# Block order of the attention heads and the table that places projections between score blocks in the second layer

A Trainium2 kernel in Tile, reviewed for correctness before it was run.

## The reference

~~~python
import math
import jax, jax.numpy as jnp
from jax import lax
import numpy as np
D_MODEL = 1024
BATCH = 1
SEQ = 1024
DEPTH = 2
N_MIXERS = 2
N_CONV_LAYERS = (DEPTH + 1) // 2
N_ATTN_LAYERS = DEPTH // 2
WIDTH = D_MODEL
N_PROJ = 4
CONV_K = 3
N_DIFF_HEADS = 8
HEAD_DIM = 64
V_DIM = 2 * HEAD_DIM
N_MAPS = 2 * N_DIFF_HEADS
NUM_BUCKETS = 32
MAX_EXACT = NUM_BUCKETS // 2
REL_MAX_DIST = 128
Q_BLOCK = 128
RMS_EPS = 1e-6
kernel_name = "hybrid_shortconv_diffattn_trunk"
def rmsnorm(x, g):
    xf = x.astype(jnp.float32)
    y = xf * lax.rsqrt(jnp.mean(xf * xf, axis=-1, keepdims=True) + RMS_EPS)
    return (y * g.astype(jnp.float32)).astype(x.dtype)
def t5_causal_bucket(dist):
    d_safe = jnp.maximum(dist, 1).astype(jnp.float32)
    large = MAX_EXACT + (jnp.log(d_safe / MAX_EXACT) / math.log(REL_MAX_DIST / MAX_EXACT)
                         * (NUM_BUCKETS - MAX_EXACT)).astype(jnp.int32)
    large = jnp.minimum(large, NUM_BUCKETS - 1)
    return jnp.where(dist < MAX_EXACT, dist, large)
def lambda_init_for(layer_idx):
    return 0.8 - 0.6 * math.exp(-0.3 * layer_idx)
def short_conv_mixer(h, w_in, w_out, conv_w):
    s = h.shape[1]
    proj = h @ w_in
    b_gate, c_gate, u, z = jnp.split(proj, N_PROJ, axis=-1)
    v = c_gate * u
    vp = jnp.pad(v, ((0, 0), (CONV_K - 1, 0), (0, 0)))
    conv = (vp[:, 0:s] * conv_w[:, 0] + vp[:, 1:s + 1] * conv_w[:, 1]
            + vp[:, 2:s + 2] * conv_w[:, 2])
    y = b_gate * conv * jax.nn.silu(z)
    return y @ w_out
def diff_attn_mixer(h, w_in, w_out, lq1, lk1, lq2, lk2, subln_g, bias_dist, lambda_init):
    bsz, s = h.shape[0], h.shape[1]
    proj = h @ w_in
    q, k, v, z = jnp.split(proj, N_PROJ, axis=-1)
    q = q.reshape(bsz, s, N_MAPS, HEAD_DIM)
    k = k.reshape(bsz, s, N_MAPS, HEAD_DIM)
    v = v.reshape(bsz, s, N_DIFF_HEADS, V_DIM)
    lam = (jnp.exp(jnp.sum(lq1.astype(jnp.float32) * lk1.astype(jnp.float32)))
           - jnp.exp(jnp.sum(lq2.astype(jnp.float32) * lk2.astype(jnp.float32)))
           + lambda_init)
    scale = HEAD_DIM ** -0.5
    n_blk = s // Q_BLOCK
    q_blocks = q.reshape(bsz, n_blk, Q_BLOCK, N_MAPS, HEAD_DIM).transpose(1, 0, 2, 3, 4)
    k_pos = jnp.arange(s, dtype=jnp.int32)
    def block(args):
        q_blk, blk_idx = args
        q_pos = blk_idx * Q_BLOCK + jnp.arange(Q_BLOCK, dtype=jnp.int32)
        logits = jnp.einsum('bqhd,bkhd->bhqk', q_blk, k,
                            preferred_element_type=jnp.float32) * scale
        dist = q_pos[:, None] - k_pos[None, :]
        bias = bias_dist[:, jnp.maximum(dist, 0)].astype(jnp.float32)
        logits = jnp.where(dist[None, None] >= 0, logits + bias[None], -jnp.inf)
        p = jax.nn.softmax(logits, axis=-1).reshape(bsz, N_DIFF_HEADS, 2, Q_BLOCK, s)
        a = p[:, :, 0] - lam * p[:, :, 1]
        o = jnp.einsum('bhqk,bkhe->bqhe', a.astype(v.dtype), v)
        return rmsnorm(o, subln_g) * (1.0 - lambda_init)
    o = lax.map(block, (q_blocks, jnp.arange(n_blk, dtype=jnp.int32)))
    o = o.transpose(1, 0, 2, 3, 4).reshape(bsz, s, N_DIFF_HEADS * V_DIM)
    return (o * jax.nn.silu(z)) @ w_out
def setup_inputs(seed: int = 0) -> dict:
    key = jax.random.key(seed)
    ks = jax.random.split(key, 13)
    f32 = jnp.float32
    x = jax.random.normal(ks[0], (BATCH, SEQ, D_MODEL), f32)
    norm_g = 1.0 + 0.02 * jax.random.normal(ks[1], (DEPTH, D_MODEL), f32)
    w_in = jax.random.normal(ks[2], (DEPTH, D_MODEL, N_PROJ * WIDTH), f32) * D_MODEL ** -0.5
    w_out = jax.random.normal(ks[3], (DEPTH, WIDTH, D_MODEL), f32) * WIDTH ** -0.5
    conv_w = jax.random.normal(ks[4], (N_CONV_LAYERS, WIDTH, CONV_K), f32) * CONV_K ** -0.5
    lambda_q1 = 0.1 * jax.random.normal(ks[5], (N_ATTN_LAYERS, HEAD_DIM), f32)
    lambda_k1 = 0.1 * jax.random.normal(ks[6], (N_ATTN_LAYERS, HEAD_DIM), f32)
    lambda_q2 = 0.1 * jax.random.normal(ks[7], (N_ATTN_LAYERS, HEAD_DIM), f32)
    lambda_k2 = 0.1 * jax.random.normal(ks[8], (N_ATTN_LAYERS, HEAD_DIM), f32)
    subln_g = 1.0 + 0.02 * jax.random.normal(ks[9], (N_ATTN_LAYERS, V_DIM), f32)
    rel_bias = 0.5 * jax.random.normal(ks[10], (NUM_BUCKETS, N_MAPS), f32)
    final_g = 1.0 + 0.02 * jax.random.normal(ks[11], (D_MODEL,), f32)
    return {"x": x, "norm_g": norm_g, "w_in": w_in, "w_out": w_out, "conv_w": conv_w,
            "lambda_q1": lambda_q1, "lambda_k1": lambda_k1, "lambda_q2": lambda_q2,
            "lambda_k2": lambda_k2, "subln_g": subln_g, "rel_bias": rel_bias,
            "final_g": final_g}
def reference(x, norm_g, w_in, w_out, conv_w, lambda_q1, lambda_k1, lambda_q2, lambda_k2,
              subln_g, rel_bias, final_g):
    s = x.shape[1]
    bias_dist = rel_bias[t5_causal_bucket(jnp.arange(s, dtype=jnp.int32))].T
    for i in range(DEPTH):
        h = rmsnorm(x, norm_g[i])
        j = i // N_MIXERS
        if i % N_MIXERS == 0:
            out = short_conv_mixer(h, w_in[i], w_out[i], conv_w[j])
        else:
            out = diff_attn_mixer(h, w_in[i], w_out[i], lambda_q1[j], lambda_k1[j],
                                  lambda_q2[j], lambda_k2[j], subln_g[j], bias_dist,
                                  lambda_init_for(i))
        x = x + out
    return rmsnorm(x, final_g)
_drawn_inputs = setup_inputs
def setup_inputs(seed=0):
    import zlib
    import numpy as np
    out = dict(_drawn_inputs(seed))
    spreads = {}
    factors = {'lambda_q1': 64.0,
     'lambda_q2': 3.051,
     'lambda_k2': 4.731,
     'subln_g': 21.768,
     'final_g': 8.003}
    for name, (base, spread) in spreads.items():
        noise = np.random.default_rng([zlib.crc32(name.encode()), seed]).standard_normal(out[name].shape)
        drawn = base * np.exp(spread * noise) if base else spread * noise
        out[name] = __import__('jax').numpy.asarray(drawn.astype(out[name].dtype))
    for name, factor in factors.items():
        out[name] = (out[name] * factor).astype(out[name].dtype)
    return out
~~~

## The kernel before

This version deadlocked:

~~~text
DeadlockException: Deadlock detected!
Tile yr_8652 (needed by I-8653, InstDMACopy from kernel.py::552) is waiting for a slot of tag 'k1' of pool 'sl' (bufs=1); all of that tag's slots are held by kt_7036.
Tile yr_8659 (needed by I-8660, InstDMACopy from kernel.py::552) is waiting for a slot of tag 'q2' of pool 'sl' (bufs=1); all of that tag's slots are held by qt_7522.
Tile qt_7868 (needed by I-7874, InstActivation from kernel.py::371) is waiting for a slot of tag 'q1' of pool 'sl' (bufs=1); all of that tag's slots are held by qt_7521.
Tile zr_7931 (needed by I-7932, InstTensorTensor from kernel.py::336) is waiting for a slot of tag 'tq' of pool 'sm' (bufs=1); all of that tag's slots are held by tq_7869.
Tile wr_8796 (needed by I-8797, InstDMACopy from kernel.py::91) is waiting for a slot of tag 'wr' (without tag= or offset=, a tile's tag is its name) of pool 'wp' (bufs=1); all of that tag's slots are held by wr_8685.
Tile wh_8687 (needed by I-8689, InstActivation from kernel.py::98) is waiting for a slot of tag 'wh' (without tag= or offset=, a tile's tag is its name) of pool 'wp' (bufs=2); all of that tag's slots are held by wh_8125, wh_8347.
Tile o_8171 (needed by I-8172, InstTensorScalarPtr from kernel.py::491) is waiting for a slot of tag 'z1' of pool 'sl' (bufs=1); all of that tag's slots are held by o_7282.
[cut]
~~~

~~~python
import math
from contextlib import ExitStack
import numpy as np
import concourse.bass as bass
import concourse.tile as tile
from concourse import mybir
from concourse._compat import with_exitstack
from concourse.masks import make_identity
F32 = mybir.dt.float32
F32R = mybir.dt.float32r
F16 = mybir.dt.float16
BF16 = mybir.dt.bfloat16
I32 = mybir.dt.int32
AF = mybir.ActivationFunctionType
ALU = mybir.AluOpType
AX = mybir.AxisListType.X
PSUM = bass.MemoryType.PSUM
DRAM = bass.MemoryType.DRAM
P = 128
D = 1024
S = 1024
KC = D // P
NH = 8
HD = 64
NMAPS = 16
NBUCK = 32
EPS = 1e-6
LAM_INIT = 0.8 - 0.6 * math.exp(-0.3)
MASK = -3.0e38
STRIP = 384
class Ring:
    def __init__(self, pool, tags):
        self.pool, self.tags, self.n = pool, tags, 0
    def tile(self, shape, dtype, name):
        tag = self.tags[self.n % len(self.tags)]
        self.n += 1
        return self.pool.tile(shape, dtype, tag=tag, name=name)
@with_exitstack
def trunk(ctx: ExitStack, tc: tile.TileContext, a: dict, out: bass.AP):
    nc = tc.nc
    V, A, G, T = nc.vector, nc.scalar, nc.gpsimd, nc.tensor
    dma = nc.sync.dma_start
    def f(t):
        return t.bitcast(F32)
    const = ctx.enter_context(tc.tile_pool(name="const", bufs=1))
    xp = ctx.enter_context(tc.tile_pool(name="xp", bufs=KC))
    wp = ctx.enter_context(tc.tile_pool(name="wp", bufs=1))
    sl = ctx.enter_context(tc.tile_pool(name="sl", bufs=1))
    sm = ctx.enter_context(tc.tile_pool(name="sm", bufs=1))
    dram = ctx.enter_context(tc.tile_pool(name="dram", bufs=1, space=DRAM))
    psm = ctx.enter_context(tc.tile_pool(name="psm", bufs=3, space=PSUM))
    pss = ctx.enter_context(tc.tile_pool(name="pss", bufs=2, space=PSUM))
    psa = ctx.enter_context(tc.tile_pool(name="psa", bufs=1, space=PSUM))
    WARM = 10
    def ring(name, n):
        return Ring(sl, [f"{name}{i}" for i in range(n)])
    r_k, r_q, r_v, r_z = ring("k", 4), ring("q", 5), ring("v", 4), ring("z", 2)
    r_p1, r_p2, r_w = ring("pa", 5), ring("pb", 3), ring("w", 1)
    y_tags = r_k.tags + r_q.tags + r_v.tags + r_p2.tags
    free = r_z.tags + r_p1.tags + r_w.tags
    g_sb = const.tile([P, 2, KC], F32, name="g_sb")
    dma(out=g_sb, in_=a["norm_g"])
    ident = const.tile([P, P], F32, name="ident")
    ones_r = const.tile([P, P], F32R, name="ones_r")
    ones = f(ones_r)
    ones16 = const.tile([P, 1], BF16, name="ones16")
    neghalf = const.tile([P, KC], F32, name="neghalf")
    cw = const.tile([P, KC, 3], F32, name="cw")
    fg = const.tile([P, KC], F32, name="fg")
    gsub = const.tile([P, 1], F32, name="gsub")
    rcol = const.tile([P, KC], F32, name="rcol")
    r_bc = const.tile([P, S], F32, name="r_bc")
    def constants():
        make_identity(nc, ident)
        V.memset(neghalf, 1.0)
        V.tensor_copy(out=ones_r, in_=neghalf[:, 0:1].to_broadcast([P, P]))
        V.memset(ones16, 1.0)
        V.memset(neghalf, -0.5)
        dma(out=cw, in_=a["conv_w"])
        V.tensor_scalar(out=cw, in0=cw, scalar1=0.5, scalar2=None, op0=ALU.mult)
        dma(out=fg, in_=a["final_g"])
        dma(out=gsub, in_=a["subln_g"])
        V.tensor_scalar(out=gsub, in0=gsub, scalar1=0.5 * (1.0 - LAM_INIT), scalar2=None, op0=ALU.mult)
    zero = sl.tile([P, 512], F16, tag=free[0], name="zero")
    V.memset(zero, 0.0)
    warm = psa.tile([P, 512], F32, tag="av", name="warm")
    for i in range(WARM):
        T.matmul(warm, lhsT=zero[:, :P], rhs=zero, start=True, stop=True)
    def unit(src, dst=None, raw=None, gain=None):
        wr = wp.tile([P, D], F32, tag="wr", bufs=1, name="wr") if raw is None else raw
        dma(out=wr, in_=src)
        wh, wl = dst or [wp.tile([P, D], F32R, tag=t, bufs=2, name=t) for t in ("wh", "wl")]
        with tc.high_priority():
            if gain is None:
                A.activation(out=wh, in_=wr, func=AF.Copy)
                G.tensor_tensor(out=wl, in0=wr, in1=f(wh), op=ALU.subtract)
            else:
                A.activation(out=wh, in_=wr, func=AF.Copy, scale=gain)
                V.scalar_tensor_tensor(out=wl, in0=wr, scalar=gain, in1=f(wh), op0=ALU.mult, op1=ALU.subtract)
        return wh, wl
    def mm3(ps, wh, wl, rh, rl, ranges, ks=range(KC)):
        for k in ks:
            s = slice(k * P, (k + 1) * P)
            for w, r in ((wh, rh), (wh, rl), (wl, rh)):
                for o, t, n in ranges:
                    T.matmul(ps[:, o:o + n], lhsT=w[:, s], rhs=r[k][:, t:t + n],
                             start=(k == 0 and r is rh and w is wh), stop=(k == KC - 1 and w is wl))
    HALF = (slice(0, 512), slice(512, 1024))
    FULL = ((0, 0, 512), (512, 512, 512))
    def new_x():
        xh = [xp.tile([P, S], F32R, tag="xh", name=f"xh{k}") for k in range(KC)]
        xl = [xp.tile([P, S], F32R, tag="xl", name=f"xl{k}") for k in range(KC)]
        return xh, xl
    def bf16_parts(sq, r1, r2, engs):
        def upper(t):
            return t.bitcast(BF16).rearrange("p (n two) -> p n two", two=2)[:, :, 1]
        engs[0].tensor_tensor(out=r1, in0=sq, in1=upper(sq), op=ALU.subtract)
        engs[1].tensor_tensor(out=r2, in0=r1, in1=upper(r1), op=ALU.subtract)
        return upper(sq), upper(r1), r2
    def col_sums(parts, n):
        cps = psa.tile([P, 512], F32, tag="av", name="cps")
        one = ones[:, 0:1] if parts[0].dtype == F32 else ones16
        for b in range(n):
            for i, part in enumerate(parts):
                T.matmul(cps[:, b:b + 1], lhsT=part[:, b * P:(b + 1) * P], rhs=one,
                         start=(i == 0), stop=(i == len(parts) - 1))
        return cps[:, :n]
    def norm_cols(sqs, n, rdst, tmp=None):
        if tmp:
            for sq in sqs[1:]:
                V.tensor_tensor(out=sqs[0], in0=sqs[0], in1=sq, op=ALU.add)
            sqs = bf16_parts(sqs[0], *tmp, (V, V))
        cps = col_sums(sqs, n)
        ms = const.tile([P, KC], F32, tag="ms", bufs=1, name="ms")
        V.tensor_scalar(out=ms[:, :n], in0=cps, scalar1=1.0 / D, scalar2=EPS, op0=ALU.mult, op1=ALU.add)
        G.tensor_tensor(out=rdst, in0=ms[:, :n], in1=neghalf[:, :n], op=ALU.pow)
    def spread(r, tiles, eng):
        n = r.shape[-1]
        rh = const.tile([P, 2, 4], F32R, tag="rh", bufs=2, name="rh")
        rh, rl = rh[:, 0, :n], rh[:, 1, :n]
        eng.tensor_copy(out=rh, in_=r)
        eng.tensor_tensor(out=rl, in0=r, in1=f(rh), op=ALU.subtract)
        for src, dg in zip((rh, rl), tiles):
            eng.tensor_tensor(out=dg, in0=ident.unsqueeze(1).to_broadcast([P, n, P]),
                              in1=f(src).unsqueeze(2).to_broadcast([P, n, P]), op=ALU.mult)
    def rows(tiles, n, at=None):
        pool, tag = at or (psa, "av")
        bps = pool.tile([P, 512], F32, tag=tag, name="bps")
        for i, dg in enumerate(tiles):
            T.matmul(bps[:, :n * P], lhsT=ones_r, rhs=dg.rearrange("p a b -> p (a b)"), start=(i == 0), stop=(i == 1))
        return bps[:, :n * P]
    def norm_rows(rsrc, dst, n, tags):
        for b0 in range(0, n, 4):
            nb = min(4, n - b0)
            dgs = sl.tile([P, 2, nb, P], F32R, tag=tags[b0 // 4 % len(tags)], name="dg")
            dgs = dgs[:, 0], dgs[:, 1]
            spread(rsrc[:, b0:b0 + nb], dgs, V)
            bps = rows(dgs, nb, (psm, "mm") if b0 else None)
            if dst is not None:
                A.activation(out=dst[:, b0 * P:(b0 + nb) * P], in_=bps, func=AF.Copy)
        return bps
    x2d = dram.tile([KC, P, S], F32, name="x2d")
    rrd = dram.tile([NH, 2, 512], F32, name="rrd")
    yd = dram.tile([NH, 2, P, 512], F32, name="yd")
    stripd = dram.tile([NMAPS, STRIP], F32, name="stripd")
    t_r2, t_acc, t_sq, t_v, t_xr, t_t = free[0], free[1], free[2], free[3], free[4:6], free[6:8]
    r_xr, r_t = Ring(sl, t_xr), Ring(sl, t_t)
    xh, xl = new_x()
    w3 = [(sl.tile([P, D], F32R, tag=y_tags[7 + 3 * u], name="w3h"),
           sl.tile([P, D], F32R, tag=y_tags[8 + 3 * u], name="w3l"),
           sl.tile([P, D], F32, tag=y_tags[9 + 3 * u], name="w3r")) for u in range(3)]
    ps3 = [[(pss.tile([P, 1024], F32, tag="sc", name="big"), FULL)],
           [(pss.tile([P, 1024], F32, tag="sc", name="big"), FULL)],
           [(psm.tile([P, 512], F32, tag="mm", name="mm"), ((0, 0, 512),)),
            (psm.tile([P, 512], F32, tag="mm", name="mm"), ((0, 512, 512),))]]
    acc = sl.tile([P, S], F32, tag=t_acc, name="acc")
    xrs = {}
    def pieces(k):
        return HALF if k == 0 else (slice(0, S),)
    def load_x(k):
        xrs[k] = r_xr.tile([P, S], F32, name="xr")
        for s in pieces(k):
            dma(out=xrs[k][:, s], in_=a["xT"][k][:, s])
    def split_x(k):
        xr = xrs.pop(k)
        for s in pieces(k):
            V.tensor_scalar(out=xh[k][:, s], in0=xr[:, s], scalar1=g_sb[:, 0, k:k + 1], scalar2=None, op0=ALU.mult)
            V.scalar_tensor_tensor(out=xl[k][:, s], in0=xr[:, s], scalar=g_sb[:, 0, k:k + 1], in1=f(xh[k])[:, s],
                                   op0=ALU.mult, op1=ALU.subtract)
        if k == 0:
            A.activation(out=acc, in_=xr, func=AF.Square)
            return
        sq = sl.tile([P, S], F32, tag=t_sq, name="sq")
        A.activation(out=sq, in_=xr, func=AF.Square)
        G.tensor_tensor(out=acc, in0=acc, in1=sq, op=ALU.add)
    for k2 in range(0, KC, 2):
        s2 = slice(k2 * P, (k2 + 2) * P)
        for u, (wh, wl, wr) in enumerate(w3):
            dma(out=wr[:, s2], in_=a["w_in0"][u][:, s2])
            if u == 0:
                load_x(k2)
        load_x(k2 + 1)
        for u, (wh, wl, wr) in enumerate(w3):
            A.activation(out=wh[:, s2], in_=wr[:, s2], func=AF.Copy)
            G.tensor_tensor(out=wl[:, s2], in0=wr[:, s2], in1=f(wh)[:, s2], op=ALU.subtract)
        for k in (k2, k2 + 1):
            split_x(k)
            for (wh, wl, _), pts in zip(w3, ps3):
                for pt, rng in pts:
                    mm3(pt, wh, wl, xh, xl, rng, ks=(k,))
        if k2 == 0:
            constants()
    with tc.high_priority(offset=100):
        norm_cols([acc], KC, rcol, (r_xr.tile([P, S], F32, name="r1"), r_xr.tile([P, S], BF16, name="r2")))
        norm_rows(rcol, r_bc, KC, [t_acc, t_xr[0]])
    r2 = sl.tile([P, S], F32, tag=t_r2, name="r2")
    V.tensor_tensor(out=r2, in0=r_bc, in1=r_bc, op=ALU.mult)
    yh = [sl.tile([P, S], F32R, tag=y_tags[2 * k], name=f"yh{k}") for k in range(KC)]
    yl = [sl.tile([P, S], F32R, tag=y_tags[2 * k + 1], name=f"yl{k}") for k in range(KC)]
    for c in range(KC):
        ps = {}
        for gi, gname in enumerate("cuzb"):
            if c == 0 and gi < 3:
                ps[gname] = [pt[:, o:o + 512] for pt, rng in ps3[gi] for o, _, _ in rng]
            else:
                wh, wl = unit(a["w_in0"][4 * c + gi])
                pt = pss.tile([P, 1024], F32, tag="sc", name="big")
                mm3(pt, wh, wl, xh, xl, FULL)
                ps[gname] = [pt[:, s] for s in HALF]
            if gname == "c":
                crs = []
                for i, s in enumerate(HALF):
                    cr = sm.tile([P, 512], F32, tag="hi", bufs=2, name="cr")
                    if c == 0:
                        A.activation(out=cr, in_=ps["c"][i], func=AF.Copy)
                    else:
                        V.tensor_tensor(out=cr, in0=ps["c"][i], in1=r2[:, s], op=ALU.mult)
                    crs.append(cr)
            elif gname == "u":
                v = sl.tile([P, S], F32, tag=t_v, name="v")
                for i, s in enumerate(HALF):
                    V.tensor_tensor(out=v[:, s], in0=ps["u"][i], in1=crs[i], op=ALU.mult)
                if c == 0:
                    V.tensor_tensor(out=v, in0=v, in1=r2, op=ALU.mult)
                t = r_t.tile([P, S], F32, name="t")
                G.tensor_scalar(out=t, in0=v, scalar1=cw[:, c, 2:3], scalar2=0.0, op0=ALU.mult, op1=ALU.add)
                for j in (1, 2):
                    V.scalar_tensor_tensor(out=t[:, j:], in0=v[:, :S - j], scalar=cw[:, c, 2 - j:3 - j],
                                           in1=t[:, j:], op0=ALU.mult, op1=ALU.add)
            elif gname == "z":
                zs = []
                for i, s in enumerate(HALF):
                    zr = sm.tile([P, 512], F32, tag="lo", bufs=2, name="zr")
                    V.tensor_tensor(out=zr, in0=ps["z"][i], in1=r_bc[:, s], op=ALU.mult)
                    th = sm.tile([P, 512], F32, tag=("dgh", "dgl")[i], name="th")
                    A.activation(out=th, in_=zr, func=AF.Tanh, scale=0.5)
                    V.scalar_tensor_tensor(out=th, in0=th, scalar=1.0, in1=zr, op0=ALU.add, op1=ALU.mult)
                    G.tensor_tensor(out=th, in0=th, in1=r_bc[:, s], op=ALU.mult)
                    zs.append(th)
                for i, s in enumerate(HALF):
                    G.tensor_tensor(out=t[:, s], in0=t[:, s], in1=zs[i], op=ALU.mult)
            else:
                for i, s in enumerate(HALF):
                    V.tensor_tensor(out=t[:, s], in0=ps["b"][i], in1=t[:, s], op=ALU.mult)
                A.activation(out=yh[c], in_=t, func=AF.Copy)
                V.tensor_tensor(out=yl[c], in0=t, in1=f(yh[c]), op=ALU.subtract)
    rb = sl.tile([NBUCK, NMAPS], F32, tag=t_r2, name="rb")
    dma(out=rb, in_=a["rel_bias"])
    oh = sl.tile([NBUCK, 256], F32, tag=t_sq, name="oh")
    dma(out=oh, in_=a["onehot"])
    bias_ps = psa.tile([P, 512], F32, tag="av", name="bias_ps")
    T.matmul(bias_ps[:NMAPS, :256], lhsT=rb, rhs=oh, start=True, stop=True)
    strip = sl.tile([NMAPS, STRIP], F32, tag=t_v, name="strip")
    V.memset(strip[:, :P - 1], MASK)
    V.tensor_copy(out=strip[:, P - 1:P + 255], in_=bias_ps[:NMAPS, :256])
    V.memset(strip[:, P + 255:], 0.0)
    dma(out=stripd, in_=strip)
    lq = sl.tile([P, 4, HD], F32, tag=t_r2, name="lq")
    dma(out=lq, in_=a["lam"].unsqueeze(0).partition_broadcast(P))
    lp = sl.tile([P, 2, HD], F32, tag=t_v, name="lp")
    V.tensor_tensor(out=lp, in0=lq[:, 0:4:2, :], in1=lq[:, 1:4:2, :], op=ALU.mult)
    ls = const.tile([P, 2], F32, name="ls")
    V.reduce_sum(out=ls, in_=lp, axis=AX)
    le = const.tile([P, 2], F32, name="le")
    A.activation(out=le, in_=ls, func=AF.Exp)
    lam = const.tile([P, 1], F32, name="lam")
    V.tensor_tensor(out=lam, in0=le[:, 0:1], in1=le[:, 1:2], op=ALU.subtract)
    V.tensor_scalar(out=lam, in0=lam, scalar1=LAM_INIT, scalar2=None, op0=ALU.add)
    lab = const.tile([P, 1], F32, name="lab")
    V.scalar_tensor_tensor(out=lab, in0=lam, scalar=-1.0, in1=lam, op0=ALU.mult, op1=ALU.max)
    V.tensor_scalar(out=lab, in0=lab, scalar1=1.0, scalar2=None, op0=ALU.add)
    V.reciprocal(out=lab, in_=lab)
    cc = const.tile([P, 1], F32, name="cc")
    V.tensor_scalar(out=cc, in0=lab, scalar1=2.0 ** 14, scalar2=None, op0=ALU.mult)
    nlam = const.tile([P, 1], F32, name="nlam")
    V.tensor_scalar(out=nlam, in0=lam, scalar1=-1.0, scalar2=None, op0=ALU.mult)
    ec2 = const.tile([P, 1], F32, name="ec2")
    V.tensor_scalar(out=ec2, in0=cc, scalar1=cc, scalar2=EPS, op0=ALU.mult, op1=ALU.mult)
    V.tensor_scalar(out=ec2, in0=ec2, scalar1=1e-37, scalar2=None, op0=ALU.max)
    xh, xl = new_x()
    acc = sl.tile([P, S], F32, tag=t_acc, name="acc")
    for d in range(KC):
        wh, wl = unit(a["w_out0"][d])
        xr = r_xr.tile([P, S], F32, name="xr")
        dma(out=xr, in_=a["xT"][d])
        pt = pss.tile([P, 1024], F32, tag="sc", name="big")
        mm3(pt, wh, wl, yh, yl, FULL)
        x2 = r_t.tile([P, S], F32, name="x2")
        V.tensor_tensor(out=x2, in0=pt, in1=xr, op=ALU.add)
        A.activation(out=xh[d], in_=x2, func=AF.Copy, scale=g_sb[:, 1, d:d + 1])
        V.scalar_tensor_tensor(out=xl[d], in0=x2, scalar=g_sb[:, 1, d:d + 1], in1=f(xh[d]),
                               op0=ALU.mult, op1=ALU.subtract)
        dma(out=x2d[d], in_=x2)
        if d == 0:
            A.activation(out=acc, in_=x2, func=AF.Square)
        else:
            sq = sl.tile([P, S], F32, tag=t_sq, name="sq")
            A.activation(out=sq, in_=x2, func=AF.Square)
            if d < KC - 1:
                G.tensor_tensor(out=acc, in0=acc, in1=sq, op=ALU.add)
    def input_norm():
        norm_cols([acc, sq], KC, rcol, (r_xr.tile([P, S], F32, name="r1"), r_xr.tile([P, S], BF16, name="r2")))
        norm_rows(rcol, r_bc, KC, [t_acc, t_xr[0]])
    heads = [dict() for _ in range(NH)]
    def proj(src, halves=(0, 1)):
        wh, wl = unit(src)
        for half in halves:
            s = HALF[half]
            pt = psm.tile([P, 512], F32, tag="mm", name="mm")
            mm3(pt, wh, wl, xh, xl, ((0, s.start, 512),))
            yield half, s, pt
    def proj_z(h, keep=None):
        for half, s, pt in proj(a["w_in1"][2 * NH + h]):
            with tc.high_priority():
                zr = sm.tile([P, 512], F32, tag="tq", name="zr")
                V.tensor_tensor(out=zr, in0=pt, in1=r_bc[:, s], op=ALU.mult)
            th = sm.tile([P, 512], F32, tag="hi", bufs=2, name="th") if keep is None else keep[:, s]
            A.activation(out=th, in_=zr, func=AF.Tanh, scale=0.5)
            V.scalar_tensor_tensor(out=th, in0=th, scalar=1.0, in1=zr, op0=ALU.add, op1=ALU.mult)
            if keep is None:
                o = heads[h]["o"]
                G.tensor_tensor(out=o[:, s], in0=o[:, s], in1=th, op=ALU.mult)
                dma(out=yd[h, half], in_=o[:, s])
            yield
    def proj_qk(h, kind, norm=False):
        own = (slice(0, HD), slice(HD, P))
        heads[h][kind] = tiles = {}
        if kind == "k":
            for m in range(2):
                tiles[m] = r_k.tile([P, S], F32R, name="kt")
        for half, s, pt in proj(a["w_in1"][(NH if kind == "k" else 0) + h], (0, 1)):
            if norm and half == 0:
                yield
            if kind == "q":
                for m in range(2):
                    tiles[m, half] = r_q.tile([P, 2, 512], F32R, name="qt")
            with tc.high_priority():
                tq = sm.tile([P, 512], F32, tag="tq", name="tq")
                if kind == "k":
                    V.scalar_tensor_tensor(out=tq, in0=pt, scalar=HD ** -0.5, in1=r_bc[:, s],
                                           op0=ALU.mult, op1=ALU.mult)
                    lo = sm.tile([P, 512], F32R, tag="lo", bufs=2, name="lo")
                    for m in range(2):
                        A.activation(out=tiles[m][own[m], s], in_=tq[own[m]], func=AF.Copy)
                        (G, V)[m].tensor_tensor(out=lo[own[m]], in0=tq[own[m]], in1=f(tiles[m])[own[m], s], op=ALU.subtract)
                        dma(out=f(tiles[m])[own[1 - m], s], in_=f(lo)[own[m]])
                else:
                    V.tensor_tensor(out=tq, in0=pt, in1=r_bc[:, s], op=ALU.mult)
                    for m in range(2):
                        qt = tiles[m, half]
                        A.activation(out=qt[own[m], 0, :], in_=tq[own[m]], func=AF.Copy)
                        G.tensor_tensor(out=qt[own[m], 1, :], in0=tq[own[m]], in1=f(qt)[own[m], 0, :], op=ALU.subtract)
                        dma(out=f(qt)[own[1 - m], ::-1, :], in_=f(qt)[own[m]])
            yield
    def proj_v(j, halves=range(4)):
        ws = [unit(a["w_v"][j, i]) for i in range(2)]
        if 0 in halves:
            vh, vl = (r_v.tile([P, KC, 256], F16, name="vt") for part in range(2))
            aux = r_w.tile([P, 4, 256], F32, name="aux")
            sq = sm.tile([P, 256], F32R, tag="sqw", name="sq")
            for k in range(KC):
                A.activation(out=aux[:, k % 4, :], in_=f(ws[k // 4][0])[:, (k % 4) * 256:(k % 4 + 1) * 256],
                             func=AF.Square, scale=g_sb[:, 1, k:k + 1])
                if k:
                    V.tensor_tensor(out=sq if k == KC - 1 else aux[:, k % 4, :], in0=aux[:, (k - 1) % 4, :],
                                    in1=aux[:, k % 4, :], op=ALU.add)
            nps = psa.tile([P, 512], F32, tag="av", name="nps")
            T.matmul(nps[:, :256], lhsT=ones_r, rhs=sq, start=True, stop=True)
            srow = aux[:, 0, :]
            half = aux[:, 1, :].bitcast(I32)
            V.tensor_scalar(out=half, in0=nps[:, :256].bitcast(I32), scalar1=24, scalar2=None, op0=ALU.logical_shift_right)
            V.tensor_scalar(out=half, in0=half, scalar1=-1, scalar2=199, op0=ALU.mult, op1=ALU.add)
            V.tensor_scalar(out=srow.bitcast(I32), in0=half, scalar1=23, scalar2=None, op0=ALU.logical_shift_left)
            sd = aux[:, 2, :].rearrange("p (a b) -> p a b", b=P)
            G.tensor_tensor(out=sd, in0=srow.rearrange("p (a b) -> p a b", b=P),
                            in1=ident.unsqueeze(1).to_broadcast([P, 2, P]), op=ALU.mult)
            us = sm.tile([P, 2], F32, tag="us", bufs=2, name="us")
            V.reduce_sum(out=us, in_=sd, axis=AX)
            V.reciprocal(out=us, in_=us)
            for h in (2 * j, 2 * j + 1):
                heads[h]["v"] = vh, vl, us[:, h % 2:h % 2 + 1], srow
        vh, vl, _, srow = heads[2 * j]["v"]
        pts = {tp: psm.tile([P, 2, 256], F32, tag="mm", name="mm") for tp in halves}
        for u, (wh, wl) in enumerate(ws):
            for tp in halves:
                for i in range(2):
                    ts = slice((2 * tp + i) * P, (2 * tp + i + 1) * P)
                    for k in range(4 * u, 4 * u + 4):
                        kk = slice((k % 4) * 256, (k % 4 + 1) * 256)
                        T.matmul(pts[tp][:, i, :], lhsT=xh[k][:, ts], rhs=wh[:, kk], start=(k == 0 and i == 0), stop=False,
                                 skip_group_check=True)
                        T.matmul(pts[tp][:, i, :], lhsT=xh[k][:, ts], rhs=wl[:, kk], start=False, stop=False,
                                 skip_group_check=True)
                        T.matmul(pts[tp][:, i, :], lhsT=xl[k][:, ts], rhs=wh[:, kk], start=False, stop=(k == KC - 1),
                                 skip_group_check=True)
            if u == 0:
                yield
        for tp in halves:
            pt = pts[tp]
            bs = slice(2 * tp, 2 * tp + 2)
            with tc.high_priority():
                tv = sm.tile([P, 2, 256], F32, tag="tq", name="tv")
                for i in range(2):
                    V.scalar_tensor_tensor(out=tv[:, i, :], in0=pt[:, i, :], scalar=rcol[:, 2 * tp + i:2 * tp + i + 1],
                                           in1=srow, op0=ALU.mult, op1=ALU.mult)
                A.activation(out=vh[:, bs, :], in_=tv, func=AF.Copy)
                G.tensor_tensor(out=vl[:, bs, :], in0=tv, in1=vh[:, bs, :], op=ALU.subtract)
        yield
    def scores(h, g, qi):
        hd = heads[h]
        qb = 2 * g + qi
        L = (qb + 1) * P
        n = max(256, L)
        st = sm.tile([P, 2], F32, tag="st", bufs=4, name="st")
        p1_ = r_p1.tile([P, S], F32, name="p1")
        p2_ = r_p2.tile([P, S], F32, name="p2")
        near = slice(max(0, L - 256), L)
        nw = min(256, L)
        off = 128 if qb == 4 else 0
        for maps in ((0, 1),) if n <= 512 else ((0,), (1,)):
            sc = pss.tile([P, len(maps), 1024 // len(maps)], F32, tag="sc", name="sc")[:, :, off:]
            for i, m in enumerate(maps):
                qt = hd["q"][m, g // 2]
                kt = hd["k"][m]
                ts = slice((qb % 4) * P, (qb % 4 + 1) * P)
                cuts = sorted({0, min(n, 512 - off), n})
                for c0, c1_ in zip(cuts, cuts[1:]):
                    for var in range(2):
                        T.matmul(sc[:, i, c0:c1_], lhsT=qt[:, var, ts], rhs=kt[:, c0:c1_],
                                 start=(var == 0), stop=(var == 1))
            ms = slice(maps[0], maps[-1] + 1)
            V.tensor_tensor(out=sc[:, :, near], in0=sc[:, :, near], in1=hd["bias"][:, ms, nw - 1::-1], op=ALU.add)
            nm = sm.tile([P, 2], F32, tag="nm", bufs=4, name="nm")
            V.tensor_reduce(out=nm[:, ms], in_=sc[:, :, :L], axis=AX, op=ALU.max, negate=True)
            for i, m in enumerate(maps):
                A.activation(out=(p1_, p2_)[m][:, :L], in_=sc[:, i, :L], func=AF.Exp, bias=nm[:, m:m + 1],
                             accum_out=st[:, m:m + 1])
        cs = sm.tile([P, 2], F32, tag="cs", bufs=2, name="cs")
        V.reciprocal(out=cs, in_=st)
        V.tensor_scalar(out=cs[:, 1:2], in0=cs[:, 1:2], scalar1=st[:, 0:1], scalar2=nlam, op0=ALU.mult, op1=ALU.mult)
        V.tensor_scalar(out=cs[:, 0:1], in0=cs[:, 0:1], scalar1=cc, scalar2=None, op0=ALU.mult)
        V.scalar_tensor_tensor(out=p1_[:, :L], in0=p2_[:, :L], scalar=cs[:, 1:2], in1=p1_[:, :L],
                               op0=ALU.mult, op1=ALU.add)
        p16 = p2_.bitcast(F16)
        ah, al = p16[:, :L], p16[:, L:2 * L]
        if qb >= 5:
            A.activation(out=p1_[:, :L], in_=p1_[:, :L], func=AF.Copy, scale=cs[:, 0:1])
            A.activation(out=ah, in_=p1_[:, :L], func=AF.Copy)
            G.tensor_tensor(out=al, in0=p1_[:, :L], in1=ah, op=ALU.subtract)
        else:
            A.activation(out=ah, in_=p1_[:, :L], func=AF.Copy, scale=cs[:, 0:1])
            V.scalar_tensor_tensor(out=al, in0=p1_[:, :L], scalar=cs[:, 0:1], in1=ah, op0=ALU.mult, op1=ALU.subtract)
        at = p1_.bitcast(F16).rearrange("p (b q) -> p b q", q=P)
        dma(out=at[:, :2 * qb + 2, :], in_=p16[:, :2 * L], transpose=True)
        hd["at", qb] = at
    def values(h, g):
        hd = heads[h]
        es = slice((h % 2) * P, (h % 2 + 1) * P)
        vh, vl, us, _ = hd["v"]
        av = psa.tile([P, 512], F32, tag="av", name="av")
        for qi in range(2):
            qb = 2 * g + qi
            at = hd["at", qb]
            for kb in range(qb + 1):
                for v, r in ((vh, kb), (vh, qb + 1 + kb), (vl, kb)):
                    T.matmul(av[:, qi * P:(qi + 1) * P], lhsT=v[:, kb, es], rhs=at[:, r, :],
                             start=(kb == 0 and r == 0 and v is vh), stop=(kb == qb and v is vl))
        if "o" not in hd:
            hd["o"] = r_z.tile([P, S], F32, name="o")
        with tc.high_priority():
            V.tensor_scalar(out=hd["o"][:, g * 256:(g + 1) * 256], in0=av[:, :256], scalar1=us, scalar2=None, op0=ALU.mult)
    def head_norm(h, half):
        o = heads[h]["o"][:, HALF[half]]
        sq = sm.tile([P, 512], F32, tag="dgh", name="sqo")
        A.activation(out=sq, in_=o, func=AF.Square)
        parts = bf16_parts(sq, sm.tile([P, 512], F32, tag="dgl", name="r1"),
                           sm.tile([P, 512], BF16, tag="r2", name="r2"), (G, G))
        yield
        cps = col_sums(parts, 4)
        rr = sm.tile([P, 4], F32, tag="rr", bufs=2, name="rr")
        V.tensor_scalar(out=rr, in0=cps, scalar1=1.0 / P, scalar2=ec2, op0=ALU.mult, op1=ALU.add)
        G.tensor_tensor(out=rr, in0=rr, in1=neghalf[:, 0:4], op=ALU.pow)
        with nc.allow_non_contiguous_dma(reason="512 single elements"):
            dma(out=rrd[h, half].rearrange("(b p) -> p b", p=P), in_=rr)
        rb = sm.tile([P, 512], F32, tag="dgh", name="rb")
        dma(out=rb, in_=rrd[h, half].unsqueeze(0).partition_broadcast(P))
        G.tensor_tensor(out=o, in0=o, in1=rb, op=ALU.mult)
        yield
    def bias_of(h):
        heads[h]["bias"] = bias = sm.tile([P, 2, 256], F32, tag="bias", bufs=2, name="bias")
        src = stripd[2 * h:2 * h + 1, :]
        dma(out=bias, in_=bass.AP(src.tensor, src.offset, [[1, P], [STRIP, 2], [1, 256]]))
    L7 = NH - 1
    blocks = [(h, qb) for h in range(L7 - 1) for qb in range(8)]
    blocks += [(h, 4 * half + i) for half in range(2) for h in (L7 - 1, L7) for i in range(4)]
    LAG = 3
    kq = {(h, kind): proj_qk(h, kind, norm=h == 0) for h in range(NH) for kind in "kq"}
    zg = {h: proj_z(h) for h in range(L7)}
    def gate7():
        sz7.append(r_k.tile([P, S], F32, name="sz7"))
        yield from proj_z(L7, sz7[0])
    sz7 = []
    zg[L7] = gate7()
    def k(h):
        next(kq[h, "k"])
    def q(h):
        next(kq[h, "q"])
    def z(h):
        next(zg[h])
    vs = {}
    def v(j, part):
        if (j, part) not in vs:
            vs[j, part] = proj_v(j, (2 * part, 2 * part + 1))
        next(vs[j, part])
    fill = {i: [] for i in range(8 * NH)}
    for h in range(L7):
        items = [(v, h // 2 + 1, h % 2)] * 2 * (h < L7 - 1) + [(k, h + 1)] * 2 + [(z, h - 1)] * 2 * (h > 0) + [(q, h + 1)] * 2
        if h == L7 - 1:
            items = [(k, L7), (k, L7), (q, L7), (q, L7), (z, h - 1), (z, h - 1), None, None, (z, h), (z, h), None, (z, L7), (z, L7)]
        for i, item in enumerate(items, 8 * h):
            fill[i].append(item)
    yh, yl, wo = [], [], []
    def split_y(h, half, yr):
        s = HALF[half]
        A.activation(out=yh[h][:, s], in_=yr, func=AF.Copy)
        (G, V)[h % 2].tensor_tensor(out=yl[h][:, s], in0=yr, in1=f(yh[h])[:, s], op=ALU.subtract)
    def fetch_y(half, r_yr):
        s = HALF[half]
        for h in range(L7):
            if h % 2 == 0:
                yr2 = r_yr.tile([P, 2, 512], F32, name="yr")
            dma(out=yr2[:, h % 2, :], in_=yd[h, half])
            split_y(h, half, yr2[:, h % 2, :])
        o7 = heads[L7]["o"]
        V.tensor_tensor(out=o7[:, s], in0=o7[:, s], in1=sz7[0][:, s], op=ALU.mult)
        split_y(L7, half, o7[:, s])
    def out_part(t0, n, x3s, wtags=None, r_yr=None):
        ts = slice(t0, t0 + n)
        acc = sm.tile([P, n], F32, tag="tq", name="acc") if n == 512 else sm.tile([P, n], F32, tag="bias", bufs=2, name="acc")
        for d in range(KC):
            wh, wl = out_unit(d, wtags, r_yr)
            xr = sm.tile([P, n], F32, tag="hi", bufs=2, name="xr")
            dma(out=xr, in_=x2d[d][:, ts])
            pt = psm.tile([P, 512], F32, tag="mm", name="mm")
            mm3(pt, wh, wl, yh, yl, ((0, t0, n),))
            x3 = x3s[d // 2][:, d % 2, :]
            with tc.high_priority():
                V.tensor_tensor(out=x3, in0=pt[:, :n], in1=xr, op=ALU.add)
            sq = None
            if d == 0:
                A.activation(out=acc, in_=x3, func=AF.Square)
            else:
                sq = sm.tile([P, n], F32, tag="dgh", name="sq")
                A.activation(out=sq, in_=x3, func=AF.Square)
                if d < KC - 1:
                    G.tensor_tensor(out=acc, in0=acc, in1=sq, op=ALU.add)
            A.activation(out=x3, in_=x3, func=AF.Copy, scale=fg[:, d:d + 1])
            yield acc, sq
    def finish(t0, n, x3s, accs):
        nb = n // P
        rc = const.tile([P, 4], F32, tag="rc", bufs=2, name="rc")
        tmp = None if t0 + n == S else (sm.tile([P, n], F32, tag="dgl", name="r1"), sm.tile([P, n], BF16, tag="r2", name="r2"))
        norm_cols(accs, nb, rc[:, :nb], tmp)
        rt = None if t0 + n == S else r_bc[:, t0:t0 + n]
        rps = norm_rows(rc, rt, nb, r_p1.tags[:1])
        for d in range(0, KC, 2):
            pair = x3s[d // 2]
            eng, r = (V, rps[:, :n]) if rt is None else (G, rt)
            eng.tensor_tensor(out=pair, in0=pair, in1=r.unsqueeze(1).to_broadcast([P, 2, n]), op=ALU.mult)
            dma(out=out[d:d + 2, :, t0:t0 + n].rearrange("d p t -> p d t"), in_=pair)
    def x3_tiles(tags, n):
        tiles = [sl.tile([P, 1024 // n, n], F32, tag=tag, name="x3") for tag in tags]
        return [t[:, i:i + 2, :] for t in tiles for i in range(0, 1024 // n, 2)]
    def out_unit(d, wtags, r_yr):
        if d == len(wo):
            dst = None if d < 2 else [sl.tile([P, D], F32R, tag=t, name="wo") for t in wtags[2 * d:2 * d + 2]]
            raw = r_yr.tile([P, D], F32, name="wr") if d % 2 else None
            wo.append(unit(a["w_out1"][d], dst, raw, gsub))
        return wo[d]
    def layer1():
        ahead = kq[0, "k"], kq[0, "q"]
        for it in ahead:
            next(it)
        input_norm()
        for it in ahead:
            next(it)
        for it in ahead:
            next(it)
        for part in (0, 0, 1, 1):
            v(0, part)
        norms = []
        for i, (h, qb) in enumerate(blocks):
            if "bias" not in heads[h]:
                bias_of(h)
            scores(h, qb // 2, qb % 2)
            for it in norms:
                next(it)
            norms = []
            for item in fill[i]:
                if item:
                    item[0](*item[1:])
            if i >= LAG and (i - LAG) % 2:
                ph, pqb = blocks[i - LAG]
                values(ph, pqb // 2)
                if pqb % 4 == 3:
                    norms.append(head_norm(ph, pqb // 4))
                    next(norms[-1])
        r_yr = Ring(sl, [r_k.tags[1], r_q.tags[r_q.n % 5]])
        q7 = [r_q.tags[(r_q.n + 1 + i) % 5] for i in range(4)]
        wtags = [None] * 4 + r_v.tags[:2] + q7 + r_k.tags[2:] + r_z.tags[:1] + r_p2.tags
        yh[:], yl[:] = new_x()
        fetch_y(0, r_yr)
        x3a = x3_tiles(r_p1.tags[4:] + r_w.tags + r_v.tags[2:], 512)
        for d, accs in enumerate(out_part(0, 512, x3a, wtags, r_yr)):
            for it in norms:
                next(it)
            norms = []
            if d in (0, 3):
                values(L7, 2 + d // 3)
            if d == 3:
                norms.append(head_norm(L7, 1))
                next(norms[0])
        fetch_y(1, r_yr)
        done = [(0, 512, x3a, accs)]
        for t0, tags in ((512, r_p1.tags[2:4]), (768, r_p1.tags[1:2] + r_z.tags[1:])):
            x3b = x3_tiles(tags, 256)
            for d, accs in enumerate(out_part(t0, 256, x3b)):
                if d == 2:
                    finish(*done.pop())
            done.append((t0, 256, x3b, accs))
        finish(*done.pop())
    with tc.manual_schedule(engines={mybir.EngineType.PE}):
        layer1()
def _onehot():
    d = np.arange(256)
    large = 16 + (np.log(np.maximum(d, 1).astype(np.float32) / np.float32(16))
                  / np.float32(math.log(8.0)) * np.float32(16)).astype(np.int32)
    b = np.where(d < 16, d, np.minimum(large, NBUCK - 1))
    m = np.zeros((NBUCK, 256), np.float32)
    m[b, np.arange(256)] += 1.0
    m[NBUCK - 1] -= 1.0
    return m
def _layout(i):
    c = np.ascontiguousarray
    w_in, w_out = np.asarray(i["w_in"]), np.asarray(i["w_out"])
    w0 = w_in[0].reshape(KC, P, 4, KC, P)[:, :, [1, 2, 3, 0]]
    w1 = w_in[1].reshape(KC, P, 4, KC, P)
    ar = {
        "xT": c(np.asarray(i["x"])[0].T).reshape(KC, P, S),
        "w_in0": c(w0.transpose(3, 2, 1, 0, 4)).reshape(32, P, D),
        "w_in1": c(w1[:, :, [0, 1, 3]].transpose(2, 3, 1, 0, 4)).reshape(24, P, D),
        "w_v": c(w_in[1][:, 2 * D:3 * D].reshape(2, 4, P, 4, 256).transpose(3, 0, 2, 1, 4)).reshape(4, 2, P, D),
        "w_out0": c(w_out[0].reshape(KC, P, KC, P).transpose(2, 1, 0, 3)).reshape(KC, P, D),
        "w_out1": c(w_out[1].reshape(KC, P, KC, P).transpose(2, 1, 0, 3)).reshape(KC, P, D),
        "norm_g": c(np.asarray(i["norm_g"]).reshape(2, KC, P).transpose(2, 0, 1)),
        "final_g": c(np.asarray(i["final_g"]).reshape(KC, P).T),
        "conv_w": c(np.asarray(i["conv_w"])[0].reshape(KC, P, 3).transpose(1, 0, 2)),
        "subln_g": c(np.asarray(i["subln_g"])[0].reshape(P, 1)),
        "rel_bias": c(np.asarray(i["rel_bias"])),
        "lam": c(np.stack([np.asarray(i[n])[0] for n in ("lambda_q1", "lambda_k1", "lambda_q2", "lambda_k2")])),
        "onehot": _onehot(),
    }
    return ar
def kernel(**inputs):
    import concourse.bacc as bacc
    from concourse.bass_utils import run_bass_kernel_spmd as run
    nc = bacc.Bacc("TRN2", target_bir_lowering=False, num_devices=1)
    arrays, aps = {}, {}
    for name, arr in _layout(inputs).items():
        arrays[f"in_{name}"] = arr
        aps[name] = nc.dram_tensor(f"in_{name}", arr.shape, mybir.dt.from_np(arr.dtype), kind="ExternalInput").ap()
    out = nc.dram_tensor("out_T", (KC, P, S), F32, kind="ExternalOutput").ap()
    with tile.TileContext(nc, schedule_with_timeline_sim=True) as tc:
        trunk(tc, aps, out)
    r = run(nc, [arrays], core_ids=[0])
    got = np.asarray(r.results[0]["out_T"]).reshape(D, S)
    return np.ascontiguousarray(got.T).reshape(1, S, D)
~~~

## The change

The attention layer goes back to walking its 64 score blocks head by head, so heads 6 and 7 no longer alternate by halves. The table `fill` is rebuilt to match. Heads 0 to 5 keep their order of value, key, gate and query projections, head 6 starts one block later, and head 7 carries the gate projections of heads 6 and 7. With head 6 finished before head 7 starts, the second query half of head 7 can take its ring slot as soon as the last score block of head 6 has run, which should end the wait over tags `q1` and `tq`.

~~~diff
--- before.py
+++ after.py
@@ -510,10 +510,9 @@
         heads[h]["bias"] = bias = sm.tile([P, 2, 256], F32, tag="bias", bufs=2, name="bias")
         src = stripd[2 * h:2 * h + 1, :]
         dma(out=bias, in_=bass.AP(src.tensor, src.offset, [[1, P], [STRIP, 2], [1, 256]]))
     L7 = NH - 1
-    blocks = [(h, qb) for h in range(L7 - 1) for qb in range(8)]
-    blocks += [(h, 4 * half + i) for half in range(2) for h in (L7 - 1, L7) for i in range(4)]
+    blocks = [(h, qb) for h in range(NH) for qb in range(8)]
     LAG = 3
     kq = {(h, kind): proj_qk(h, kind, norm=h == 0) for h in range(NH) for kind in "kq"}
     zg = {h: proj_z(h) for h in range(L7)}
     def gate7():
@@ -532,12 +531,21 @@
         if (j, part) not in vs:
             vs[j, part] = proj_v(j, (2 * part, 2 * part + 1))
         next(vs[j, part])
     fill = {i: [] for i in range(8 * NH)}
-    for h in range(L7):
-        items = [(v, h // 2 + 1, h % 2)] * 2 * (h < L7 - 1) + [(k, h + 1)] * 2 + [(z, h - 1)] * 2 * (h > 0) + [(q, h + 1)] * 2
-        if h == L7 - 1:
-            items = [(k, L7), (k, L7), (q, L7), (q, L7), (z, h - 1), (z, h - 1), None, None, (z, h), (z, h), None, (z, L7), (z, L7)]
+    for h in range(NH):
+        items = []
+        if h < L7 - 1:
+            items += [(v, h // 2 + 1, h % 2)] * 2
+        if h < L7:
+            items += [(k, h + 1)] * 2
+        if h:
+            items += [(z, h - 1)] * 2
+        if h < L7:
+            items += [(q, h + 1)] * 2
+        else:
+            items = [None, (z, h - 1), (z, h - 1), None, (z, h), (z, h)]
+        items = [None] * (h == L7 - 1) + items
         for i, item in enumerate(items, 8 * h):
             fill[i].append(item)
     yh, yl, wo = [], [], []
     def split_y(h, half, yr):
~~~

## The check

The check is the build for the chip, then a run in the instruction-level simulator with its race detector on. The run must end, and the outputs must be finite and agree with the reference within bounds. The ways it can end:

A. it passes
B. a data race: two accesses to the same memory (SBUF, PSUM or DRAM) that nothing orders, a PSUM bank conflict among them
C. a semaphore race: a wait that different increments can meet, or an increment or clear that is not ordered with a wait and can change what the wait sees
D. deadlock or hang: instructions wait on each other for ever, whether the build finds the cycle, the simulator stops, or the run times out
E. NaN or inf turns up in an output or on the way
F. wrong values: finite, but they differ from the reference by more than the check allows
G. a read of memory that was never written or still holds another tile's data, or an access out of bounds
H. the build refuses the kernel: no space, an operand or instruction that the hardware rules do not allow, or a check of the builder such as low-precision accumulation
I. the chip stops the program with an error

## The review, before the run

**Slots behind the old deadlock.** Head 6 takes query tags q4, q0, q1, q2 and head 7 takes q3, q4, q0, q1. The last of these, q1, is read until scores(6,7). The table for head 6 is now `[None, k, k, z, z, q, q]`, so the second query half of head 7 is issued at i=54. Its `tq` tile stays held until scores(6,7) at i=55. The next user of `tq` is gate 6 at i=57. PE needs nothing from `tq` in between, so the old cycle is closed.

**Other rings, i=48 to 63.**
- Keys of head 7 take k2 and k3, last read at i=47. `sz7` takes k0, last read at i=55. Both are safe.
- `o` of head 6 takes z0 after head 4's gate store at i=45. `o` of head 7 takes z1 after gate 5 at i=52. Both are safe.
- `p1` has five tags. A pair's first block is consumed four iterations later, so the ring suffices.

**Output stage.** `r_yr` gets k1 and q2, both finished with head 6. v2 and v3 are first written by x3 at d=4 and d=6, after `values(L7, 3)` at d=3. `wo[0]` and `wo[1]` keep both `wh` slots, and later units have their own destinations. The `dgh` chain sqo, sq, rb has no PE instruction waiting on a later one. No deadlock found.

**Gate against values, head by head.** In one iteration the order is `scores`, pending `norms`, `fill[i]`, then `values`. With `LAG = 3`, `values(h, 3)` runs at i = 8(h+1)+2. The second part of `head_norm(h, 1)` runs at 8(h+1)+3, before that iteration's fill.
- Heads 0 to 4: the gate is at offsets +4 and +5 of the next head. Safe.
- Head 5: the leading `None` puts the gate at i=51 and 52. The norm finishes at i=51 before the fill. Safe.
- Head 6: `items = [None, (z, h - 1), (z, h - 1), None, (z, h), (z, h)]` starts at 56, so half 0 is at i=57 and half 1 at i=58. Half 0 is safe, since `head_norm(6, 0)` ended at i=55. Half 1 is not.

At i=58, `values(6, 3)` belongs to block 55 and comes after the fill. The second call of `proj_z(6)` therefore traces `G.tensor_tensor(out=o[:, s], in0=o[:, s], in1=th, op=ALU.mult)` over columns 512:1024 first. `values(6, 2)` wrote columns 512:768 at i=56. Nothing has written 768:1024 of this tile, and the z0 bytes there are still head 4's `o`.

Tile orders accesses as traced. It makes the later write of `values` wait for this read, so the schedule cannot repair the order. The same step runs `dma(out=yd[h, half], in_=o[:, s])`, so `yd[6, 1]` also leaves before `head_norm(6, 1)`, which ends at i=59. If the read were let through, the result would still be wrong.

Head 7 does not share this. `gate7` writes only `sz7`, and `fetch_y` multiplies `o7` after its norm.

**Remaining checks.** Values of head 7 are complete: g=0 and g=1 at i=60 and 62, g=2 and g=3 inside `out_part`. Generator counts match: two steps for each k, q, z and v part, with the one extra step for head 0 taken before the loop. Shapes, dtypes and PSUM use are unchanged by the edit. The numerics are unchanged apart from the misplaced gate.

**Least trust:** the second `(z, h - 1)` in the head 7 list, one or more slots too early. The build should finish, and the simulator should refuse the read of `o` of head 6, columns 768:1024.

A 3%, B 1%, C 1%, D 9%, E 4%, F 7%, G 73%, H 1%, I 1%.
Forecast: G.

## The result

The version read memory that it had not written, or went out of bounds.

~~~text
RuntimeError: Attempt to read data for sbuf tensor o_7910 (id: 940) accessed memory that's potentially conflicting with
  - o_6566 (line 37, id: 768)
~~~

## The repair

A later version passed the same check. Against the failing version:

~~~diff
--- before.py
+++ after.py
@@ -543,7 +543,7 @@
         if h < L7:
             items += [(q, h + 1)] * 2
         else:
-            items = [None, (z, h - 1), (z, h - 1), None, (z, h), (z, h)]
+            items = [None, (z, h), (z, h), None, (z, h - 1), (z, h - 1)]
         items = [None] * (h == L7 - 1) + items
         for i, item in enumerate(items, 8 * h):
             fill[i].append(item)
~~~

## Why

**The fault.** The list for head 7 in the new table, `items = [None, (z, h - 1), (z, h - 1), None, (z, h), (z, h)]`, places the gate of head 6 at i=57 and i=58. Each `(z, 6)` advances `proj_z(6)` by one half. The second call therefore gates columns 512:1024 of head 6's `o` at i=58.

**What fills those columns.** In one trip of the block loop the order is `scores`, the pending `norms`, the `fill[i]` items, then `values`. With `LAG = 3`, `values` runs on even i for the pair ending in `blocks[i - 3]`.
- i=56, block 53 = (6,5): `values(6, 2)` writes columns 512:768.
- i=58, block 55 = (6,7): `values(6, 3)` writes columns 768:1024. It then starts `head_norm(6, 1)`, whose second step runs at i=59, before that trip's fill.

At i=58 the fill comes first, so `G.tensor_tensor(out=o[:, s], in0=o[:, s], in1=th, op=ALU.mult)` is traced before `values(6, 3)` and before the norm. It reads 256 columns of head 6's tile that nothing has written. The store to `yd[6, 1]` in the same step also leaves too early.

**The message.** `o` comes from `r_z`, which has two tags, so heads of equal parity share a slot: head 6 follows head 4 in `z0`. The simulator objects that `o_7910` meets `o_6566`, two tiles named `o`. "line 37" is the `return self.pool.tile(...)` of `Ring.tile`. This fits head 6 reading bytes that still belong to head 4's `o`. Waiting cannot help: accesses are ordered as traced, so the late write waits for the early read.

**Why only head 6.** From the table and the lag, the second half of a gate is safe from offset 3 of the following head onward. Heads 0 to 4 have it at offset 5, head 5 at offset 4, head 6 at offset 2.

**The earlier version.** By the same count, the table before the change gated head 6's second half at i=57, while `values(6, 2)` and `values(6, 3)` came at i=60 and i=62. The misplacement was already there; that version stopped at the deadlock first.

**The repair.** It swaps the pairs: `[None, (z, h), (z, h), None, (z, h - 1), (z, h - 1)]`. Head 6's gate moves to i=60 and i=61, after the norm's last step at i=59, so both the read and the store to `yd[6, 1]` see finished data. This is a cure, since it changes what the gate reads. Head 7's gate may go early because `gate7` leaves head 7's `o` alone: apart from scratch tiles its result goes to `sz7`, in `k0`, last read by head 6's scores at i=55. Its product with `o7` is taken later, in `fetch_y`.

The repair is that one line, and the passing run shows it suffices. The new `blocks` order, the rest of the table rewrite and `[None] * (h == L7 - 1)` stay as they were and need no correction. By the count, moving only the second `(z, h - 1)` to i=59 would also put the gate behind the norm (not run).

**Not settled.** The message names neither the reading instruction nor the heads. Both are inferred from code order and from the repair, which moves nothing but the gates of heads 6 and 7.

## On a chip

Yes, by the code: the gate would multiply head 4's leftovers in columns 768:1024 and un-normalised values in 512:768, and would send both to `yd[6, 1]`, which `fetch_y(1, r_yr)` feeds to the output projection. The result would be finite but wrong numbers for head 6 in the second half of the sequence. No chip run is shown.

## The review in hindsight

The review was right in letter and in cause. The deciding step was to fix the order inside one trip, "`scores`, pending `norms`, `fill[i]`, then `values`", and then to set the gate's trip against the trip of `values` for every head. That put "At i=58, `values(6, 3)` belongs to block 55 and comes after the fill" next to the second `proj_z(6)` call. From the two-tag ring it also named the old owner of the bytes, head 4, which fits the pair of `o` tiles in the message.

Its finding that the old slot cycle was closed agrees with the run, which reached a data read.

One small flaw: "one or more slots too early" leaves the distance open, although its own count gives it. The norm ends at i=59 before the fill, so the gate's second half was exactly one slot too early.

## What to carry to other kernels

When work is placed by a table of trip numbers, write down for each item the trip of its producer and the order of steps within a trip, and do it for the last loop member on its own, since its list may be written by hand, as here. Where the fill runs before `values`, a fill item on the same trip as the `values` call it depends on is already too early. A version that stops at a deadlock says nothing about reads behind it, so recount the whole table after the deadlock is removed.
